# A change to a kernel

A Trainium2 kernel in raw Bass. Each change is traced through the code before it is run; then its result is given, and at the end why.

## The inputs

From the reference program:

~~~python
D_MODEL = 1024
BATCH = 1
SEQ = 256
DEPTH = 2
CHUNK = 64
HEAD_DIM = 64
ROPE_THETA = 10000.0
NORM_EPS = 1e-6
A_GROUPS = 4
A_WIDTH = A_GROUPS * HEAD_DIM
A_BLOCK = 128
B_Q_HEADS = 8
B_KV_HEADS = 2
B_WINDOW = 128
B_WIN_CHUNKS = B_WINDOW // CHUNK
C_HEADS = 4
C_LATENT = 128
C_IDX_HEADS = 4
C_IDX_DIM = 64
C_TOPK_MAX = 256
C_Q_BLOCK = 128
D_GROUPS = 4
D_GROUP_DIM = 64
D_WIDTH = D_GROUPS * D_GROUP_DIM
D_POOL_SIZES = (2, 4, 8, 16)
N_BRANCH = 4
FFN_HIDDEN = ((-(-8 * D_MODEL // 3) + 255) // 256) * 256
IN_SIZES = (
    2 * A_WIDTH,
    B_Q_HEADS * HEAD_DIM,
    B_KV_HEADS * HEAD_DIM,
    B_KV_HEADS * HEAD_DIM,
    C_HEADS * HEAD_DIM,
    C_LATENT,
    C_IDX_HEADS * C_IDX_DIM,
    C_IDX_DIM,
    C_IDX_HEADS,
    D_WIDTH,
    N_BRANCH * D_MODEL,
)
IN_WIDTH = int(sum(IN_SIZES))
kernel_name = 'hybrid_gated_streaming_block'
~~~

The reference program's inputs, by name, type and shape:

~~~text
x: float32 [1, 256, 1024]
positions: int32 [1, 256]
norm_mix: float32 [2, 1024]
w_in: float32 [2, 1024, 6340]
a_v_gain: float32 [2, 256]
a_w_spatial: float32 [2, 4, 128, 128]
a_b_spatial: float32 [2, 4, 128]
a_w_out: float32 [2, 256, 1024]
b_q_gain: float32 [2, 64]
b_k_gain: float32 [2, 64]
b_sinks: float32 [2, 8]
b_w_out: float32 [2, 512, 1024]
c_q_gain: float32 [2, 64]
c_k_gain: float32 [2, 64]
c_latent_gain: float32 [2, 128]
c_w_uk: float32 [2, 128, 64]
c_w_uv: float32 [2, 128, 64]
c_w_out: float32 [2, 256, 1024]
d_w_group: float32 [2, 4, 64, 64]
d_scale: float32 [2, 256]
d_w_out: float32 [2, 256, 1024]
w_o: float32 [2, 1024, 1024]
norm_ffn: float32 [2, 1024]
w_gate_up: float32 [2, 1024, 5632]
w_down: float32 [2, 2816, 1024]
~~~

## The kernel

This version passes the check below. Parts that the changes do not touch are left out, as marked.

~~~python
from contextlib import ExitStack
import numpy as np
import concourse.bass as bass
from concourse import mybir
F32 = mybir.dt.float32
F32R = mybir.dt.float32r
I32 = mybir.dt.int32
ALU = mybir.AluOpType
ACT = mybir.ActivationFunctionType
AX_X = mybir.AxisListType.X
P = 128
D_MODEL = 1024
SEQ = 256
DEPTH = 2
CHUNK = 64
HD = 64
# ... lines 17 to 23 left out
TB = SEQ // P
KT = D_MODEL // P
C_ZA, C_BQ, C_BK, C_BV, C_CQ, C_LAT, C_IQ, C_IK, C_IW, C_ZD, C_ZG = (
    0, 512, 1024, 1152, 1280, 1536, 1664, 1920, 1984, 1988, 2244)
IN_WIDTH = C_ZG + 4 * D_MODEL
N = 512
PIECES = 4
FC = 256
NF = FFN // FC
SCALE = HD ** -0.5
# ... lines 34 to 38 left out
PROJ = [("idx", C_LAT, C_ZD - C_LAT), ("kv", C_BK, N), ("bq", C_BQ, N), ("za", C_ZA, N), ("zd", C_ZD, 256)]
# ... lines 40 to 42 left out
def plan_units():
# ... lines 44 to 47 left out
    for j, (name, _, _) in enumerate(PROJ):
        add(("proj", name), [("in", PROJ[j][1], PROJ[j][2], h) for h in range(2)])
# ... lines 50 to 67 left out
UNITS, FIRST = plan_units()
NU = len(UNITS)
RING = 5
assert NU % RING == 0
SLOT = []
for kind, _, _, k in UNITS:
    SLOT.append(SLOT[-1] if kind == "half" and k == 1 else len(set(SLOT)))
# ... lines 75 to 78 left out
ATTN = [("B", 0, 0), ("B", 0, 1), ("B", 1, 0), ("B", 1, 1), ("C", 0, 0), ("C", 0, 1)]
def turned_blocks(i):
    return 1 if ATTN[i][0] == "B" else ATTN[i][2] + 1
def main_uses():
# ... lines 83 to 85 left out
        for tb in range(TB):
            uses.append(((*name, tb), 2 * pair + tb))
        pair = 1 - pair
    for name, _, _ in PROJ:
        chunk(("proj", name))
# ... lines 91 to 106 left out
def mixer_uses():
    def turned(stage):
        return [((stage, tb, h), (2 + h) if tb == 0 else h) for tb in range(TB) for h in range(2)]
    uses = turned("hT")
# ... lines 111 to 115 left out
    for i, (m, _, tb) in enumerate(ATTN):
# ... lines 117 to 126 left out
        for tb in range(TB):
# ... lines 128 to 132 left out
    for name, bank in uses:
# ... lines 134 to 150 left out
HALVED = 2
# ... lines 152 to 155 left out
    def __init__(self, sem, per_layer, early=0):
        self.sem, self.per_layer, self.early = sem, per_layer, early
    def nth(self, l, n):
        return self.sem, l * self.per_layer + (n + self.early)
def trunk_kernel(nc, x, positions, norm_mix, w_in, a_v_gain, a_w_spatial, a_b_spatial, a_w_out,
# ... lines 161 to 164 left out
    with ExitStack() as ctx:
        def sb(name, shape, dt=F32):
            return ctx.enter_context(nc.sbuf_tensor(name, shape, dt))
        def sem(name):
            return ctx.enter_context(nc.semaphore(name))
        ring_at = -(-nc.sbuf_base // 32) * 32
        w_lo = sb("w_lo", [P, RING, PIECES, N], F32R)
        w_raw = nc.alloc_sbuf_tensor_at("w_raw", [P, RING, PIECES, N], F32, offset=ring_at)
        w_hi = sb("w_hi", [P, RING, PIECES, N], F32R)
        xs = sb("xs", [P, TB, D_MODEL])
        act_hi = sb("act_hi", [P, KT, SEQ], F32R)
        act_lo = sb("act_lo", [P, KT, SEQ], F32R)
# ... lines 177 to 225 left out
        g_mix = sb("g_mix", [P, KT])
# ... lines 227 to 236 left out
        big = ctx.enter_context(nc.psum_tensor("big", [P, 4, N], F32))
        mix = ctx.enter_context(nc.psum_tensor("mix", [P, 4, N], F32))
# ... lines 239 to 243 left out
            return early[-1]
        landed = [signal(f"landed{s}", 16 * sum(dmas_of(u) for u in UNITS[s::RING])) for s in range(RING)]
        gain_in = signal("gain_in", 16)
        params_in = signal("params_in", 16 * N_PARAMS)
        late_params_in = signal("late_params_in", 16 * N_LATE_PARAMS)
        x_in = [[sem(f"x_in{tb}{h}") for h in range(2)] for tb in range(TB)]
        pos_in = sem("pos_in")
        mid_in = signal("mid_in", 32)
        hi_ready = sem("hi_ready")
# ... lines 253 to 258 stand in the diff
        place_free = signal("place_free", NU)
        main_full = [signal(f"main_full{b}", MAIN_PER[b]) for b in range(4)]
        main_drained = [signal_from_1(f"main_drained{b}", MAIN_PER[b]) for b in range(4)]
        mix_full = [signal(f"mix_full{b}", MIX_PER[b]) for b in range(4)]
        mix_drained = [signal_from_1(f"mix_drained{b}", MIX_PER[b]) for b in range(4)]
        squares = {n: signal(f"squares_{n}", 1 if n[0] in "KQ" else 2) for n in NORMS}
        ms_ready = signal("ms_ready", len(NORMS))
        rstd_ready = signal("rstd_ready", len(NORMS))
        scales_ready = signal("scales_ready", 2)
        act_hi_ready = signal("act_hi_ready", 12)
# ... lines 269 to 294 left out
        alone_dve, alone_pe, alone_sp, alone_act = (sem(f"alone_{e}") for e in ("dve", "pe", "sp", "act"))
        def main_bank(*use):
            return MAIN[use][0]
        def mix_bank(*use):
            return MIX[use][0]
# ... lines 300 to 308 left out
        def mix_is_full(l, *use):
            bank, n = MIX[use]
            return mix_full[bank].nth(l, n + 1)
# ... lines 312 to 314 left out
        def mix_is_free(l, *use):
            bank, n = MIX[use]
            return mix_drained[bank].nth(l, n)
        def unit_landed(l, u):
            s = u % RING
            return landed[s].nth(l, 16 * sum(dmas_of(q) for q in UNITS[s:u + 1:RING]))
        def parts_split(l, u, half=1):
            n = l * NU + u + 1
            return n + min(n, HALVED) - (1 - half)
        def high_part(l, u, half=1):
# ... lines 325 to 330 stand in the diff
        def halves_of(l, u):
            return [(0, 0, 2), (1, 2, 4)] if l * NU + u < HALVED else [(1, 0, unit_pieces(u))]
        def unit_pieces(u):
            return PIECES // 2 if UNITS[u][0] == "half" else PIECES
        def unit_cols(u):
            return UNITS[u][2] if UNITS[u][0] == "in" else N
        def splits_in(l, slot):
            if slot >= SLOTS - 2:
                return [(l + 1, slot - SLOTS + 2)] if l + 1 < DEPTH else []
            if slot == AT["wo", 0] + 1:
# ... lines 341 to 343 left out
        def arrived(u):
            return w_raw[:, u % RING, 0:unit_pieces(u), 0:unit_cols(u)]
# ... lines 346 to 349 left out
        def tok(tb):
            return slice(tb * P, (tb + 1) * P)
        def keys(tb):
            return P * (tb + 1)
        def mask_cols(tb):
            return slice(0, P) if tb == 0 else slice(P, P + SEQ)
# ... lines 356 to 383 left out
        def _(sp):
            def load_positions():
                sp.dma_start(pos_i[:], positions[0].rearrange("(t p) -> p t", p=P),
                             allow_slow_non_contiguous=True).then_inc(pos_in, 16)
            def load_tokens(tb, h):
                cols = slice(h * N, (h + 1) * N)
                sp.dma_start(xs[:, tb, cols], x[0, tok(tb), cols]).then_inc(x_in[tb][h], 16)
            def load_unit(l, u):
                kind, a, b, h = UNITS[u]
                s = u % RING
# ... lines 394 to 410 stand in the diff
                    sp.dma_start(dst.rearrange("p (k c) n -> p k (c n)", k=2),
                                 w_out[a][l].rearrange("(k p) n -> p k n", p=P)).then_inc(landed[s].sem, 16)
                elif kind == "half":
                    sp.dma_start(dst[:, 0:2], w_out[a][l, h * P:(h + 1) * P, :].rearrange("p (c n) -> p c n", c=2)
                                 ).then_inc(landed[s].sem, 16)
                elif kind == "out4":
                    sp.dma_start(dst, w_out[a][l, :, b * N:(b + 1) * N].rearrange("(k p) n -> p k n", p=P)
                                 ).then_inc(landed[s].sem, 16)
                elif kind == "wo":
                    sp.dma_start(dst, w_o[l, rows, a * N:(a + 1) * N].rearrange("(k p) n -> p k n", p=P)
                                 ).then_inc(landed[s].sem, 16)
                elif kind == "gu":
                    for half in range(2):
                        c0 = half * FFN + a * FC
                        sp.dma_start(dst[:, :, half * FC:(half + 1) * FC],
                                     w_gate_up[l, rows, c0:c0 + FC].rearrange("(k p) n -> p k n", p=P)
                                     ).then_inc(landed[s].sem, 16)
                else:
                    sp.dma_start(dst.rearrange("p (k c) n -> p k (c n)", k=2),
                                 w_down[l, a * FC:(a + 1) * FC, :].rearrange("(k p) n -> p k n", p=P)
                                 ).then_inc(landed[s].sem, 16)
            def load_gain(l):
                if l == 0:
                    sp.dma_start(gain_rows, norm_mix[0].rearrange("(k p) -> k p", p=P)).then_inc(gain_in.sem, 16)
                    return
                sp.wait_ge(*act_lo_ready.nth(l - 1, 4))
                sp.dma_start(g_mix[:], norm_mix[l].rearrange("(k p) -> p k", p=P),
                             allow_slow_non_contiguous=True).then_inc(gain_in.sem, 16)
            def load_params(l):
# ... lines 440 to 449 left out
                for dst, src in params:
                    sp.dma_start(dst, src, allow_slow_non_contiguous=True).then_inc(params_in.sem, 16)
            def load_late_params(l):
# ... lines 453 to 458 left out
                    (s_grp[:], d_scale[l].rearrange("(a p) -> p a", p=P)),
                    (b_sp[:], a_b_spatial[l].rearrange("g i -> i g")),
                    (g_ffn[:], norm_ffn[l].rearrange("(k p) -> p k", p=P)),
                )
                assert len(params) == N_LATE_PARAMS
                for dst, src in params:
                    sp.dma_start(dst, src, allow_slow_non_contiguous=True).then_inc(late_params_in.sem, 16)
            def load_middle(l):
                sp.wait_ge(*main_is_drained(l, "proj", "kv", 1))
                sp.dma_start(v_mid[0:CHUNK], v_b[CHUNK:P, 0]).then_inc(mid_in.sem, 16)
# ... lines 469 to 478 stand in the diff
                    load_unit(l, u)
                    if (l, u) == (0, RING):
                        load_params(0)
                    if (l, u) == (0, RING + 2):
                        load_late_params(0)
                    if u == FIRST["gate", "A", 1] and l + 1 < DEPTH:
                        load_gain(l + 1)
                    if u == FIRST["gate", "A", 0] + 2:
                        load_middle(l)
            for tb in range(TB):
                for c in range(2):
                    sp.wait_ge(*main_drained[main_bank("dn", c, tb)].nth(DEPTH, 0))
                    cols = slice(c * N, (c + 1) * N)
                    sp.dma_start(out[0, tok(tb), cols], xs[:, tb, cols]).then_inc(stored, 16)
            sp.wait_ge(stored, 2 * TB * 16)
        @block.gpsimd
        def _(pool):
# ... lines 496 to 578 left out
                    if (l, name) == (0, "mix"):
                        averages_of_pools()
                    else:
                        power(l, name)
        @block.scalar
        def _(act):
            def tables():
                act.wait_ge(const_angles, ANGLE_STEPS)
                nc.scalar.activation(sin_t[:, :, 1, :], reduced[:, 0], ACT.Sin).then_inc(const_sin, 1)
                nc.scalar.activation(cos_t[:, :, 0, :], reduced[:, 1], ACT.Sin).then_inc(const_sin, 1)
# ... lines 589 to 594 stand in the diff
                        act.wait_ge(*unit_landed(l, u))
                        nc.scalar.activation(high(u)[:, a:b], arrived(u)[:, a:b], ACT.Copy).then_inc(hi_ready, 1)
            def sum_squares(name, col, src, dst):
                nc.scalar.activation(dst, src, ACT.Square, accum_out=ss[:, NORMS.index(name), col:col + 1]
                                     ).then_inc(squares[name].sem, 1)
            def x_squares(l, name, tb):
                if name == "ffn":
                    for c in range(2):
                        act.wait_ge(*main_is_drained(l, "wo", c, tb))
                else:
                    for h in range(2):
                        act.wait_ge(x_in[tb][h], 16)
                    for c in range(2):
                        act.wait_ge(*main_drained[main_bank("dn", c, tb)].nth(l, 0))
# ... lines 609 to 619 stand in the diff
                for h in halves:
                    act.wait_ge(*mix_is_drained(l, stage, tb, h))
                    nc.scalar.activation(act_hi[:, 4 * h:4 * h + 4, tok(tb)], by4(sq[:, h, :]), ACT.Copy
                                         ).then_inc(act_hi_ready.sem, 1)
            def high_merged(l, tb):
                for h in range(2):
                    act.wait_ge(*mix_is_full(l, "mT", tb, h))
                    nc.scalar.activation(act_hi[:, 4 * h:4 * h + 4, tok(tb)],
                                         by4(mix[:, mix_bank("mT", tb, h), :]), ACT.Copy, scale=0.5
                                         ).then_inc(act_hi_ready.sem, 1)
            def project_out(l, name, tb):
                bank = main_bank("proj", name, tb)
                z = big[:, bank, :]
                r = rstd[:, NORMS.index("mix"), tb:tb + 1]
                drained = main_drained[bank].sem
                act.wait_ge(*main_is_full(l, "proj", name, tb))
                if name == "idx":
                    if tb == 0:
                        act.wait_ge(*rstd_ready.nth(l, NORMS.index("mix") + 1))
                    nc.scalar.activation(lat[:, tb, :], z[:, 0:P], ACT.Copy, scale=r)
                    nc.scalar.activation(heads_a[:, tb, 0:5, :],
                                         z[:, P:P + 5 * HD].rearrange("p (h d) -> p h d", d=HD), ACT.Copy,
                                         scale=r)
                    nc.scalar.activation(idx_w[:, tb, :], z[:, P + 5 * HD:P + 5 * HD + 4], ACT.Copy, scale=r
                                         ).then_inc(drained, 1)
                    act.wait_ge(*main_is_drained(l, "proj", name, tb))
                    sum_squares("lat", tb, lat[:, tb, :], junk[:, tok(tb)])
                elif name == "kv":
                    nc.scalar.activation(heads_b[:, tb, 0:2, :],
                                         z[:, 0:P].rearrange("p (h d) -> p h d", d=HD), ACT.Copy, scale=r)
                    nc.scalar.activation(v_b[:, tb, :], z[:, P:2 * P], ACT.Copy, scale=r)
                    nc.scalar.activation(heads_b[:, tb, 2:6, :],
                                         z[:, 2 * P:4 * P].rearrange("p (h d) -> p h d", d=HD), ACT.Copy,
                                         scale=r).then_inc(drained, 1)
                    act.wait_ge(*main_is_drained(l, "proj", name, tb))
# ... lines 655 to 657 left out
                elif name == "bq":
                    act.wait_ge(*mix_is_full(l, "TI", 1))
                    nc.scalar.activation(heads_a[:, tb, :, :], z.rearrange("p (h d) -> p h d", d=HD),
                                         ACT.Copy, scale=r).then_inc(drained, 1)
                    act.wait_ge(*main_is_drained(l, "proj", name, tb))
# ... lines 663 to 665 left out
                elif name == "za":
                    nc.scalar.activation(za[:, tb, :], z, ACT.Copy, scale=r).then_inc(drained, 1)
                    act.wait_ge(*main_is_drained(l, "proj", name, tb))
                    nc.scalar.activation(merged[:, tb, 0:N], za[:, tb, :], ACT.Square,
                                         scale=float(np.sqrt(GELU_A))).then_inc(za_squared.sem, 1)
                else:
                    nc.scalar.activation(zd[:, tb, :], z[:, 0:256], ACT.Copy, scale=r).then_inc(drained, 1)
            def drain(l, dst, *use, src=None, func=ACT.Copy, scale=1.0):
                act.wait_ge(*mix_is_full(l, *use))
                nc.scalar.activation(dst, mix[:, mix_bank(*use), :] if src is None else src, func, scale=scale
                                     ).then_inc(mix_drained[mix_bank(*use)].sem, 1)
            def drain_pairs(l, name, first, banks, last_cols=N):
                for k in range(banks):
                    n = last_cols if k == banks - 1 else N
                    drain(l, qk_t[:, first + 2 * k:first + 2 * k + n // SEQ, :], *((name, k) if name != "TC" else (name,)),
                          src=mix[:, mix_bank(*((name, k) if name != "TC" else (name,))), 0:n].rearrange("p (a t) -> p a t", t=SEQ))
            def gate_tanh(l, b, c, tb):
                bank = main_bank("gate", b, c, tb)
# ... lines 684 to 687 left out
                elif c == 0 and tb == 0:
                    act.wait_ge(*scales_ready.nth(l, 1))
                nc.scalar.activation(gates[:, tb, c, :], big[:, bank, :], ACT.Tanh, scale=rs_half[:, 0, tb:tb + 1]
                                     ).then_inc(main_drained[bank].sem, 1)
            def exps(l, i):
                _, _, tb = ATTN[i]
                act.wait_ge(*row_max.nth(l, i + 1))
                if i > 0:
                    act.wait_ge(*mix_is_full(l, "T", i - 1, turned_blocks(i - 1) - 1))
# ... lines 697 to 710 left out
            def y_high(l, dst, scale, *use, n=None):
                act.wait_ge(*mix_is_full(l, *use))
                src = mix[:, mix_bank(*use), :] if n is None else mix[:, mix_bank(*use), 0:n]
                return nc.scalar.activation(dst, src.rearrange("p (k t) -> p k t", k=2), ACT.Copy, scale=scale)
            def steps(l, s):
                for j, (name, _, _) in enumerate(PROJ):
# ... lines 717 to 719 left out
                if s == PE_AT["wT"]:
                    drain(l, spatial_t[:], "wT", src=by4(mix[:, mix_bank("wT"), :]))
                if s == PE_AT["latT"]:
                    drain(l, lat_t[:], "latT", src=mix[:, mix_bank("latT"), 0:SEQ])
                if s == PE_AT["TI"]:
                    drain_pairs(l, "TI", 0, 2, SEQ)
                if s == PE_AT["kv"]:
                    kv = mix[:, mix_bank("kv"), 0:2 * P].rearrange("p (t v d) -> p t v d", t=TB, v=2)
                    act.wait_ge(*mix_is_full(l, "kv"))
                    nc.scalar.activation(heads_c[:, :, 0, :], kv[:, :, 0, :], ACT.Copy)
                    drain(l, v_c[:], "kv", src=kv[:, :, 1, :])
# ... lines 731 to 734 left out
                for tb in range(TB):
                    if s == PE_AT[f"idx{tb}"]:
                        if tb == 1:
                            act.wait_ge(*indexed.nth(l, 1))
                        for odd in range(2):
                            drain(l, logits[:, odd::2, 0:keys(tb)], "idx", tb, odd,
                                  src=score_view(mix_bank("idx", tb, odd), tb), func=ACT.Relu, scale=SCALE * 0.5)
# ... lines 742 to 755 left out
                if s == PE_AT["TQ"]:
                    for kv in range(2):
                        bank = mix_bank("TQ", kv)
                        drain(l, chunked_queries(kv).rearrange("p (c a q) -> p a c q", a=2, q=CHUNK), "TQ", kv,
                              src=mix[:, bank, :].rearrange("p (a c q) -> p a c q", a=2, q=CHUNK))
# ... lines 761 to 767 left out
                if s == PE_AT["mixed"]:
                    drain(l, mixed[:], "mixed", src=mix[:, mix_bank("mixed"), :].rearrange("p (a t) -> p a t", a=2))
                if s == PE_AT["yaT"]:
                    y_high(l, y_ac_hi[:], 0.5, "yaT").then_inc(y_hi.sem, 1)
                if s == PE_AT["ydT"]:
                    for odd in range(2):
                        part = slice(HD * odd, HD * odd + HD)
                        act.wait_ge(*mix_is_full(l, "ydT", odd))
                        for a in range(2):
                            e = nc.scalar.activation(y_d_hi[part, a, :],
                                                     mix[part, mix_bank("ydT", odd), a * SEQ:(a + 1) * SEQ],
                                                     ACT.Copy, scale=s_grp[part, a:a + 1])
                    e.then_inc(y_hi.sem, 1)
                for i, (m, kv, tb) in enumerate(ATTN):
                    if s == T_AT[i]:
                        for k in range(turned_blocks(i)):
                            drain(l, probs_t[:, k], "T", i, k, src=by4(mix[:, mix_bank("T", i, k), :]))
                    if s == Y_AT[i]:
# ... lines 786 to 788 left out
                        y_high(l, hi[:, k0:k0 + 2, tok(tb)], 1.0, "Y", i, n=2 * P).then_inc(y_hi.sem, 1)
# ... lines 790 to 793 left out
                for f in range(NF):
                    if s == EVICT_AT[f]:
                        for tb in range(TB):
                            act.wait_ge(*mix_is_full(l, "hid", f, tb))
                            nc.scalar.activation(y_h_hi[:, 2 * (f % 2):2 * (f % 2) + 2, tok(tb)],
                                                 mix[:, mix_bank("hid", f, tb), 0:FC].rearrange("p (k t) -> p k t", k=2),
                                                 ACT.Copy).then_inc(hid_hi.sem, 1)
                    if s == HID_AT[f]:
                        for tb in range(TB):
                            if f == 0 and tb == 0:
                                act.wait_ge(*scales_ready.nth(l, 2))
                            act.wait_ge(*mix_is_full(l, "gu", f, tb))
                            if f >= 2:
                                act.wait_ge(*mix_is_drained(l, "gu", f - 2, tb))
                            nc.scalar.activation(gates[:, tb, 0, FC * (f % 2):FC * (f % 2) + FC],
                                                 mix[:, mix_bank("gu", f, tb), 0:FC], ACT.Tanh,
# ... lines 810 to 815 stand in the diff
                    first_gained(0, 0)
                    first_gained(1, 0)
                    split(0, 0, 1)
                    first_gained(0, 1)
                    first_gained(1, 1)
                    split(0, 1, 1)
                    x_squares(0, "mix", 0)
                for s in range(SLOTS):
                    if s in STEPS_FIRST or (l, s) == (0, 2):
                        steps(l, s)
# ... lines 826 to 847 left out
                if l + 1 < DEPTH:
                    for tb in range(TB):
                        high_gained(l + 1, "hT", tb)
                        x_squares(l + 1, "mix", tb)
        @block.vector
        def _(dve):
# ... lines 854 to 875 left out
            def gain_half(l, stage, tb, h):
                gain = g_mix if stage == "hT" else g_ffn
                dve.wait_ge(*mix_is_full(l, stage, tb, h))
                if tb == 1:
                    dve.wait_ge(*gained_low(l, stage, 0, h))
                bank = mix_bank(stage, tb, h)
                nc.vector.tensor_tensor(by4(sq[:, h, :]), by4(mix[:, bank, :]),
                                        over_tokens(gain[:, 4 * h:4 * h + 4]), ALU.mult
                                        ).then_inc(mix_drained[bank].sem, 1)
            def gain_low(l, stage, tb, h):
                dve.wait_ge(*act_hi_ready.nth(l, (0 if stage == "hT" else 8) + 2 * tb + h + 1))
                nc.vector.tensor_tensor(act_lo[:, 4 * h:4 * h + 4, tok(tb)], by4(sq[:, h, :]),
                                        act_hi[:, 4 * h:4 * h + 4, tok(tb)].bitcast(F32), ALU.subtract
                                        ).then_inc(act_lo_ready.sem, 1)
            def first_low(tb, h):
                bank = mix_bank("hT", tb, h)
                dve.wait_ge(*act_hi_ready.nth(0, 2 * h + tb + 1))
# ... lines 893 to 899 stand in the diff
            def split_high(u):
                dve.wait_ge(first_in[u], 16)
                nc.vector.tensor_copy(high(u)[:, 0:2], arrived(u)[:, 0:2]).then_inc(first_high, 1)
            def gained(l, stage, tb):
                for h in range(2):
                    gain_half(l, stage, tb, h)
                for h in range(2):
                    gain_low(l, stage, tb, h)
            def averages_centred():
                dve.wait_ge(const_pool, POOL_CONSTS)
# ... lines 910 to 912 left out
            def merged_low(l, tb):
                for h in range(2):
                    bank = mix_bank("mT", tb, h)
                    dve.wait_ge(*act_hi_ready.nth(l, 4 + 2 * tb + h + 1))
                    nc.vector.scalar_tensor_tensor(out=act_lo[:, 4 * h:4 * h + 4, tok(tb)], in0=by4(mix[:, bank, :]),
                                                   scalar=0.5, in1=act_hi[:, 4 * h:4 * h + 4, tok(tb)].bitcast(F32),
                                                   op0=ALU.mult, op1=ALU.subtract
                                                   ).then_inc(mix_drained[bank].sem, 1)
            def mean_square(l, name, src, width):
                nc.vector.tensor_scalar(ms[:, NORMS.index(name), 0:NORM_WIDTH[name]], src, 1.0 / width, EPS,
# ... lines 923 to 941 left out
            def norm_heads(l, name, tile, tb, gains):
# ... lines 943 to 946 left out
                for h0, h1, g in gains:
                    last = nc.vector.tensor_tensor(tile[:, tb, h0:h1], tile[:, tb, h0:h1],
                                                   g_head[:, g:g + 1, :].to_broadcast([P, h1 - h0, HD]), ALU.mult)
                step(l, last)
            def rope(l, kind, tile, out_tile, tb, heads, places, last):
# ... lines 952 to 959 left out
                for n, (h0, h1, copies, at) in enumerate(places):
                    for k in range(copies):
                        dst = out_tile[:, tb, at + k:at + k + copies * (h1 - h0 - 1) + 1:copies, :]
                        ins = nc.vector.tensor_tensor(dst, tile[:, tb, h0:h1], rope_t[:, h0:h1], ALU.add)
                if last:
                    ins.then_inc(roped[kind].sem, 1)
                    dve.wait_ge(*roped[kind].nth(l, 1))
# ... lines 967 to 983 left out
            def top_k(l, tb, rounds):
                acc = mask_c[:, mask_cols(tb)]
                for _ in rounds:
# ... lines 987 to 1008 left out
            def gated(l):
                dve.wait_ge(*mix_is_full(l, "spatial"))
                bank = mix_bank("spatial")
                for g in range(A_GROUPS):
                    cols = slice(g * HD, (g + 1) * HD)
# ... lines 1014 to 1018 left out
            def softmax_in(l, i):
                m, kv, tb = ATTN[i]
                for odd in range(2):
                    dve.wait_ge(*mix_is_full(l, "S", i, odd))
# ... lines 1023 to 1069 left out
            def merge(l, b, c, tb):
                bank = main_bank("out", b, c, tb)
                dst = merged[:, tb, c * N:(c + 1) * N]
                dve.wait_ge(*main_is_full(l, "out", b, c, tb))
                dve.wait_ge(*main_is_drained(l, "gate", b, c, tb))
                t = dst if b == BRANCHES[0] else gates[:, tb, c, :]
                nc.vector.scalar_tensor_tensor(out=t, in0=gates[:, tb, c, :], scalar=1.0, in1=big[:, bank, :],
# ... lines 1077 to 1082 left out
                nc.vector.tensor_tensor(dst, dst, t, ALU.add).then_inc(main_drained[bank].sem, 1)
            merges = [0]
            def add_residual(l, *use):
                _, c, tb = use
                bank = main_bank(*use)
                dst = xs[:, tb, c * N:(c + 1) * N]
                dve.wait_ge(*main_is_full(l, *use))
                nc.vector.tensor_tensor(dst, big[:, bank, :], dst, ALU.add).then_inc(main_drained[bank].sem, 1)
            def hidden(l, f, tb):
                bank = mix_bank("gu", f, tb)
                cols = slice(FC * (f % 2), FC * (f % 2) + FC)
                h = gates[:, tb, 1, cols]
                dve.wait_ge(*ffn_tanh.nth(l, 2 * f + tb + 1))
                if f >= 2:
                    dve.wait_ge(*mix_is_full(l, "hid", f - 2, tb))
# ... lines 1098 to 1101 left out
            def hidden_low(l, f, tb):
                bank = mix_bank("hid", f, tb)
                k = slice(2 * (f % 2), 2 * (f % 2) + 2)
                dve.wait_ge(*hid_hi.nth(l, 2 * f + tb + 1))
                nc.vector.tensor_tensor(y_h_lo[:, k, tok(tb)], mix[:, bank, 0:FC].rearrange("p (k t) -> p k t", k=2),
                                        y_h_hi[:, k, tok(tb)].bitcast(F32), ALU.subtract
                                        ).then_inc(mix_drained[bank].sem, 1)
            def steps(l, s):
# ... lines 1110 to 1126 left out
                for tb in range(TB):
                    if s == 2 + tb + (1 if l == 0 else 0):
                        if l == 0:
                            dve.wait_ge(const_sin, 4)
                        dve.wait_ge(*main_is_drained(l, "proj", "idx", tb))
# ... lines 1132 to 1148 left out
                if s == 12:
# ... lines 1150 to 1157 left out
                    dve.wait_ge(*mix_is_full(l, "TQ", 1))
# ... lines 1159 to 1175 left out
                if s == PE_AT["ydT"]:
                    dve.wait_ge(*y_hi.nth(l, 2))
                    for odd in range(2):
                        part = slice(HD * odd, HD * odd + HD)
# ... lines 1180 to 1194 left out
                for i, (m, kv, tb) in enumerate(ATTN):
                    if s == Y_AT[i]:
                        k0 = 2 * kv if m == "B" else 0
                        hi, lo = Y[m]
                        y_low(l, 3 + i, hi[:, k0:k0 + 2, tok(tb)], lo[:, k0:k0 + 2, tok(tb)], 1.0, "Y", i, cols=2 * P)
# ... lines 1200 to 1228 left out
            for l in range(DEPTH):
                count[0] = merges[0] = 0
                if l == 0:
                    dve.wait_ge(gain_turned, 1)
                    nc.vector.tensor_copy(g_mix[:], big[:, 2, 0:KT]).then_inc(gain_placed, 1)
# ... lines 1234 to 1273 left out
                for tb in range(TB):
                    for c in range(2):
                        add_residual(l, "dn", c, tb)
                    if l + 1 < DEPTH:
                        gained(l + 1, "hT", tb)
        @block.tensor
        def _(pe):
            def segment(l, use, parts, tb, hi, lo, releases, first=True, last=True, needs=()):
                bank = main_bank(*use) if use in MAIN else None
                if bank is not None:
                    dst, full = big[:, bank, :], main_full[bank].sem
                    if first:
                        pe.wait_ge(*main_is_free(l, *use))
                else:
                    bank = mix_bank(*use)
                    dst, full = mix[:, bank, :], mix_full[bank].sem
# ... lines 1290 to 1292 left out
                for n, (u, piece, k) in enumerate(parts):
# ... lines 1294 to 1300 left out
                    xh, xl = hi[:, k, tok(tb)], lo[:, k, tok(tb)]
                    wh, wl = w_hi[:, u % RING, piece, 0:w], w_lo[:, u % RING, piece, 0:w]
                    end = last and n == len(parts) - 1
                    ins = nc.tensor.matmul(dst[:, 0:w], xh, wh, start=first and n == 0, stop=False)
                    if n == 0 and -1 in releases:
                        ins.then_inc(place_free.sem, 1)
                    nc.tensor.matmul(dst[:, 0:w], xh, wl, start=False, stop=False)
                    ins = nc.tensor.matmul(dst[:, 0:w], xl, wh, start=False, stop=end)
                    if end:
                        ins.then_inc(full, 1)
                    elif n in releases:
                        ins.then_inc(place_free.sem, 1)
            def first_products(half, kind):
                bank = main_bank("proj", PROJ[0][0], 0)
                _, a, b = halves_of(0, 0)[half]
                if kind == 0:
                    if half == 0:
                        pe.wait_ge(*main_is_free(0, "proj", PROJ[0][0], 0))
                        pe.wait_ge(*act_hi_ready.nth(0, 1))
                    pe.wait_ge(*high_part(0, 0, half))
                elif kind == 1:
                    pe.wait_ge(*low_part(0, 0, half))
                elif half == 0:
                    pe.wait_ge(*gained_low(0, "hT", 0, 0))
                for k in range(a, b):
                    nc.tensor.matmul(big[:, bank, 0:unit_cols(0)], (act_lo if kind == 2 else act_hi)[:, k, tok(0)],
                                     (w_lo if kind == 1 else w_hi)[:, 0, k, 0:unit_cols(0)],
                                     start=kind == 0 and k == 0, stop=False)
            def turn(l, stage, tb, halves=range(2)):
                src = merged if stage == "mT" else xs
                for h in halves:
                    bank = mix_bank(stage, tb, h)
                    if stage == "hT":
                        pe.wait_ge(x_in[tb][h], 16)
                    if stage == "mT":
                        pe.wait_ge(*main_is_drained(l, "out", BRANCHES[-1], h, tb))
                    elif stage == "h2T":
                        pe.wait_ge(*main_is_drained(l, "wo", h, tb))
                    else:
                        pe.wait_ge(*main_drained[main_bank("dn", h, tb)].nth(l, 0))
# ... lines 1341 to 1348 stand in the diff
                    use = (name, k) if name != "TC" else (name,)
                    bank = mix_bank(*use)
                    pe.wait_ge(*mix_is_free(l, *use))
                    for p in range(2 * k, min(2 * k + 2, pairs)):
                        for tb in range(TB):
                            ins = nc.tensor.transpose(
                                mix[:, bank, (p % 2) * SEQ + tb * P:(p % 2) * SEQ + (tb + 1) * P],
                                tile[:, tb, 2 * p:2 * p + 2, :].rearrange("p h d -> p (h d)"), ident[:])
                    ins.then_inc(mix_full[bank].sem, 1)
            def scores(l, uses, tb, q_pair, k_pair):
                for odd in range(2):
                    pe.wait_ge(*mix_is_free(l, *uses, odd))
                for a in range(2):
                    for odd in range(2):
                        bank, half = mix_bank(*uses, odd), slice(HD * odd, HD * odd + HD)
                        ins = nc.tensor.matmul(score_view(bank, tb)[:, a, :], qk_t[half, q_pair + a, tok(tb)],
# ... lines 1365 to 1367 left out
            def attention(l, s):
                for i, (m, kv, tb) in enumerate(ATTN):
                    if s == Y_AT[i]:
# ... lines 1371 to 1373 left out
                        if m == "B":
# ... lines 1375 to 1377 left out
                            for cc in range(2):
                                n, cols = chunk_keys(tb, cc), slice(kv * HD, (kv + 1) * HD)
                                v = v_mid[:, cols] if (tb, cc) == (1, 0) else v_b[0:n, tb, cols]
                                for odd in range(2):
                                    dst = mix[HD * odd:HD * odd + HD, bank, 0:2 * P].rearrange("p (a t) -> p a t", a=2)
                                    ins = nc.tensor.matmul(
                                        dst[:, :, cc * CHUNK:(cc + 1) * CHUNK], v,
# ... lines 1385 to 1396 left out
                for i, (m, kv, tb) in enumerate(ATTN):
                    if s == S_AT[i]:
# ... lines 1399 to 1403 left out
                        for cc in range(2):
                            c = 2 * tb + cc
                            for odd in range(2):
                                half = slice(HD * odd, HD * odd + HD)
                                bank = mix_bank("S", i, odd)
                                dst = mix[:, bank, cc * P:(cc + 1) * P].rearrange("p (d k) -> p d k", d=2)
# ... lines 1410 to 1414 left out
                                ins = nc.tensor.matmul(dst, chunked_queries(kv)[half, c * P:(c + 1) * P], window,
# ... lines 1416 to 1430 left out
            def steps(l, s):
# ... lines 1432 to 1448 left out
                if s == PE_AT["kv"]:
# ... lines 1450 to 1452 left out
                    for tb in range(TB):
                        ins = nc.tensor.matmul(mix[:, bank, tb * P:(tb + 1) * P], lat_t[:, tok(tb)],
# ... lines 1455 to 1465 left out
                if s == PE_AT["mixed"]:
# ... lines 1467 to 1469 left out
                    for tb in range(TB):
                        pe.wait_ge(*main_is_drained(l, "proj", "zd", tb))
                    pe.wait_ge(*mix_is_free(l, "mixed"))
                    for a in range(2):
                        c0 = a * SEQ
                        for odd in range(2):
                            g, part = 2 * a + odd, slice(HD * odd, HD * odd + HD)
                            nc.tensor.matmul(mix[part, bank, c0:c0 + SEQ], zd[:, 0, g * HD:(g + 1) * HD],
                                             pool_a[:, g, :], start=True, stop=False)
                        for odd in range(2):
                            g, part = 2 * a + odd, slice(HD * odd, HD * odd + HD)
# ... lines 1481 to 1483 left out
                if s == PE_AT["ydT"]:
# ... lines 1485 to 1487 left out
                    for a in range(2):
                        for odd in range(2):
                            part, bank = slice(HD * odd, HD * odd + HD), mix_bank("ydT", odd)
# ... lines 1491 to 1500 left out
                if s == PE_AT["spatial"]:
# ... lines 1502 to 1505 left out
                    for g in range(A_GROUPS):
                        dst = mix[:, bank, :].rearrange("p (t c) -> p t c", t=TB)[:, :, g * HD:(g + 1) * HD]
                        ins = nc.tensor.matmul(dst, spatial_t[:, g, :], merged[:, :, N + g * HD:N + (g + 1) * HD],
# ... lines 1509 to 1523 left out
            def chunk(l, use, unit, tb, carried):
                parts = [(unit + h, piece, 4 * h + piece) for h in range(2) for piece in range(PIECES)]
                segment(l, (*use, tb), parts, tb, act_hi, act_lo,
                        ({-1} if tb == 0 and carried else set()) | ({PIECES - 1} if tb == 1 else set()))
            pe.wait_ge(warm_in, 1)
            zeros = rope_t[:].rearrange("p h d -> p (h d)")
            def products_of_zeros(n):
                for _ in range(n):
                    nc.tensor.matmul(big[:, 3, 0:SEQ], zeros[:, 0:P], zeros[:, 0:SEQ], start=True, stop=True)
# ... lines 1533 to 1535 left out
            nc.tensor.matmul(big[:, 2, 0:KT], gain_rows, ident[0:KT, 0:KT], start=True, stop=True).then_inc(gain_turned, 1)
            for l in range(DEPTH):
                def project_first(l, block, h, pieces=range(PIECES)):
                    pe.wait_ge(*gained_low(l, "hT", block, h))
                    releases = {PIECES - 1} if (h, block) == (0, 1) else set()
                    if l > 0 and (h, block) == (0, 0):
                        releases = {-1}
                    segment(l, ("proj", PROJ[0][0], block), [(h, piece, 4 * h + piece) for piece in pieces],
                            block, act_hi, act_lo, releases, first=h == 0, last=h == 1 and PIECES - 1 in pieces)
                if l == 0:
                    turn(l, "hT", 0, [0])
                    products_of_zeros(2)
                    turn(l, "hT", 1, [0])
                    for half, kind in ((0, 0), (0, 1), (0, 2), (1, 0)):
                        first_products(half, kind)
                    for tb in range(TB):
                        turn(l, "hT", tb, [1])
                    for half, kind in ((1, 2), (1, 1)):
                        first_products(half, kind)
# ... lines 1555 to 1557 left out
                    for _, a, b in halves_of(0, 1):
                        for tb in range(TB):
                            project_first(l, tb, 1, range(a, b))
                else:
                    project_first(l, 0, 0)
                    turn(l, "hT", 1)
# ... lines 1564 to 1568 left out
                for j, (name, _, _) in enumerate(PROJ):
                    for tb in range(TB):
                        if j > 0:
                            steps(l, 2 * j + tb)
                            chunk(l, ("proj", name), 2 * j, tb, True)
                for b in BRANCHES:
# ... lines 1575 to 1580 left out
                    if OUT_K[b] == 2:
                        unit = FIRST["out", b]
                        halves = UNITS[unit][0] == "half"
# ... lines 1584 to 1586 left out
                        elif b == "D":
# ... lines 1588 to 1608 left out
                def wo(l, c, tb):
                    parts = [(u0 + 2 * c + h, piece, 4 * h + piece) for h in range(2) for piece in range(PIECES)]
                    releases = {(0, 0): {-1}, (0, 1): set(), (1, 0): {PIECES - 1}, (1, 1): {-1, PIECES - 1}}[tb, c]
                    needs = {PIECES * h: mix_is_drained(l, "mT", tb, h) for h in range(2)} if c == 0 else {}
                    segment(l, ("wo", c, tb), parts, tb, act_hi, act_lo, releases, needs=needs)
# ... lines 1614 to 1619 left out
                def gate_up(l, f, tb, halves=(0, 1)):
                    unit = FIRST["gu", f]
                    for h in halves:
                        parts = [(unit + h, piece, 4 * h + piece) for piece in range(PIECES)]
# ... lines 1624 to 1626 left out
                        if tb == 1 and h == 0:
                            releases = {PIECES - 1}
                        needs = {0: act_lo_ready.nth(l, 4 + 2 * tb + h + 1)} if f == 0 else {}
                        segment(l, ("gu", f, tb), parts, tb, act_hi, act_lo, releases, first=h == 0, last=h == 1,
# ... lines 1631 to 1670 left out
                if l + 1 < DEPTH:
                    turn(l + 1, "hT", 0)
                down(l, NF - 1, [1])
_INS = ['x', 'positions', 'norm_mix', 'w_in', 'a_v_gain', 'a_w_spatial', 'a_b_spatial', 'a_w_out',
# ... lines 1675 to 1677 left out
def kernel(**inputs):
# ... lines 1679 to 1682 left out
    for name in _INS:
        a = np.ascontiguousarray(inputs[name])
        arrays[f"in_{name}"] = a
        args.append(nc.dram_tensor(f"in_{name}", a.shape, mybir.dt.from_np(a.dtype), kind="ExternalInput").ap())
    args.append(nc.dram_tensor("out_y", (1, SEQ, D_MODEL), F32, kind="ExternalOutput").ap())
# ... lines 1688 to 1690 left out
~~~

## The check

Each version is built for the chip and then run in the instruction-level simulator with its race detector on. The run must end, and the outputs must be finite and agree with the reference within bounds. A version can fail by a data race, a semaphore race, a deadlock, NaN or inf, wrong values, a read of memory that it has not written, or a refusal by the build. The simulator fills memory that was never written with NaN and refuses most reads of bytes that still belong to an earlier tile. The race detector takes semaphore waits and drains, with what follows from them, as order. Queue order serves between TensorE's matmuls and transposes, except in the row-tile case below; on another engine it does not order a compute instruction's write after an earlier compute instruction's read, whatever the distance. It also counts as data races, when nothing orders them, two engines on one PSUM bank and 32-partition quadrant, reads included; two matmuls from different row tiles of one tiling mode into one bank and quadrant; and two Pool instructions in which different Q7 cores both read or both write the same 16 partitions, the cores being counted from each operand's start partition. A wait on an engine's compute instruction covers its earlier compute instructions. Most reads of SBUF or PSUM bytes last written under another tensor's name are refused, padding included.

## Change 1, to the kernel above

~~~diff
--- before.py
+++ after.py
@@ -253,6 +253,7 @@
         lo_ready = sem("lo_ready")
         first_in = [sem(f"first_in{u}") for u in range(HALVED)]
         first_high = sem("first_high")
+        first_turned = sem("first_turned")
         gain_turned = sem("gain_turned")
         gain_placed = sem("gain_placed")
         warm_in = sem("warm_in")
@@ -325,6 +326,10 @@
             return (hi_ready if half else first_high), l * NU + u + 1
         def low_part(l, u, half=1):
             return lo_ready, parts_split(l, u, half)
+        def turned_at(l, stage, tb, h, j):
+            if (l, stage, tb, h) == (0, "hT", 0, 0) and j >= 2:
+                return big[:, main_bank("proj", PROJ[0][0], 1), (j - 2) * P:(j - 1) * P]
+            return mix[:, mix_bank(stage, tb, h), j * P:(j + 1) * P]
         def gained_low(l, stage, tb, h):
             n = 2 * h + tb if (l, stage) == (0, "hT") else 2 * tb + h
             return act_lo_ready.nth(l, (0 if stage == "hT" else 4) + n + 1)
@@ -394,17 +399,7 @@
                 sp.wait_ge(*place_free.nth(l, u + 1)).then_inc(alone_sp, 1)
                 rows = slice(h * PIECES * P, (h + 1) * PIECES * P)
                 dst = w_raw[:, s]
-                if l == 0 and u < HALVED:
-                    for half, k in ((0, slice(0, 2)), (1, slice(2, 4))):
-                        sp.dma_start(dst[:, k, 0:b], w_in[l, rows, a:a + b].rearrange("(k p) n -> p k n", p=P)[:, k]
-                                     ).then_inc(first_in[u] if half == 0 else landed[s].sem, 16)
-                        if (u, half) == (0, 0):
-                            load_tokens(1, 0)
-                        elif (u, half) == (0, 1):
-                            for tb in range(TB):
-                                load_tokens(tb, 1)
-                            load_positions()
-                elif kind == "in":
+                if kind == "in":
                     sp.dma_start(dst[:, :, 0:b], w_in[l, rows, a:a + b].rearrange("(k p) n -> p k n", p=P)
                                  ).then_inc(landed[s].sem, 16)
                 elif kind == "out2":
@@ -469,10 +464,14 @@
                 sp.dma_start(v_mid[CHUNK:P], v_b[0:CHUNK, 1]).then_inc(mid_in.sem, 16)
             load_tokens(0, 0)
             load_gain(0)
+            load_tokens(1, 0)
+            for tb in range(TB):
+                load_tokens(tb, 1)
+            load_positions()
             for l in range(DEPTH):
-                load_unit(l, 0)
-                load_unit(l, 1)
                 if l > 0:
+                    load_unit(l, 0)
+                    load_unit(l, 1)
                     load_params(l)
                     load_late_params(l)
                 for u in range(2, NU):
@@ -589,6 +588,12 @@
                 act.wait_ge(const_sin, 2)
                 nc.scalar.activation(sin_t[:, :, 0, :], sin_t[:, :, 1, :], ACT.Copy, scale=-1.0).then_inc(const_sin, 1)
                 nc.scalar.activation(cos_t[:, :, 1, :], cos_t[:, :, 0, :], ACT.Copy).then_inc(const_sin, 1)
+            def load_first(u):
+                _, a, b, h = UNITS[u]
+                rows = slice(h * PIECES * P, (h + 1) * PIECES * P)
+                for half, k in ((0, slice(0, 2)), (1, slice(2, 4))):
+                    act.dma_start(w_raw[:, u, k, 0:b], w_in[0, rows, a:a + b].rearrange("(k p) n -> p k n", p=P)[:, k]
+                                  ).then_inc(first_in[u] if half == 0 else landed[u].sem, 16)
             def split(l, u, only=None):
                 for half, a, b in halves_of(l, u):
                     if only in (None, half):
@@ -609,11 +614,13 @@
                 spare = gates[:, tb] if (l, name) == (0, "mix") else (logits, probs)[tb][:]
                 sum_squares(name, tb, xs[:, tb, :], spare.rearrange("p h k -> p (h k)"))
             def first_gained(tb, h):
-                bank = mix_bank("hT", tb, h)
-                act.wait_ge(*mix_is_full(0, "hT", tb, h))
                 for j in range(4):
                     k = 4 * h + j
-                    e = nc.scalar.activation(act_hi[:, k, tok(tb)], mix[:, bank, j * P:(j + 1) * P], ACT.Copy,
+                    if (tb, h, j) == (0, 0, 0):
+                        act.wait_ge(first_turned, 1)
+                    elif j == (2 if (tb, h) == (0, 0) else 0):
+                        act.wait_ge(*mix_is_full(0, "hT", tb, h))
+                    e = nc.scalar.activation(act_hi[:, k, tok(tb)], turned_at(0, "hT", tb, h, j), ACT.Copy,
                                              scale=g_mix[:, k:k + 1])
                 e.then_inc(act_hi_ready.sem, 1)
             def high_gained(l, stage, tb, halves=range(2)):
@@ -810,6 +817,8 @@
                                                  scale=rs_half[:, 1, tb:tb + 1]).then_inc(ffn_tanh.sem, 1)
             for l in range(DEPTH):
                 if l == 0:
+                    for u in range(HALVED):
+                        load_first(u)
                     act.wait_ge(warm_in, 1)
                     nc.scalar.activation(act_spare[:], rope_t[:, 0, 0:1], ACT.Copy).then_inc(alone_act, 1)
                     act.wait_ge(gain_placed, 1)
@@ -893,7 +902,7 @@
                 for j in range(4):
                     k = 4 * h + j
                     ins = nc.vector.scalar_tensor_tensor(
-                        out=act_lo[:, k, tok(tb)], in0=mix[:, bank, j * P:(j + 1) * P], scalar=g_mix[:, k:k + 1],
+                        out=act_lo[:, k, tok(tb)], in0=turned_at(0, "hT", tb, h, j), scalar=g_mix[:, k:k + 1],
                         in1=act_hi[:, k, tok(tb)].bitcast(F32), op0=ALU.mult, op1=ALU.subtract)
                 ins.then_inc(act_lo_ready.sem, 1)
                 dve.wait_ge(*gained_low(0, "hT", tb, h)).then_inc(mix_drained[bank].sem, 1)
@@ -1341,8 +1350,10 @@
                     pe.wait_ge(*mix_is_free(l, stage, tb, h))
                     for j in range(4):
                         k = 4 * h + j
-                        ins = nc.tensor.transpose(mix[:, bank, j * P:(j + 1) * P], src[:, tb, k * P:(k + 1) * P],
+                        ins = nc.tensor.transpose(turned_at(l, stage, tb, h, j), src[:, tb, k * P:(k + 1) * P],
                                                   ident[:])
+                        if (l, stage, tb, h, j) == (0, "hT", 0, 0, 1):
+                            ins.then_inc(first_turned, 1)
                     ins.then_inc(mix_full[bank].sem, 1)
             def turn_pairs(l, name, first, tile, pairs):
                 for k in range((pairs + 1) // 2):
~~~

### Trace

1. The hunks in order.
- New semaphore `first_turned`.
- New helper `turned_at`: for (0,"hT",0,0) with j=2,3 it returns `big` bank of ("proj","idx",1), columns 0:128 and 128:256; otherwise the old `mix` slice.
- `load_unit` loses its branch for units 0 and 1 of layer 0, which also issued `load_tokens(1,0)`, both `load_tokens(tb,1)` and `load_positions`.
- SP issues those loads after `load_gain(0)`, and issues units 0 and 1 only for l>0.
- New `load_first(u)` on the Activation queue: `w_raw` places 0 and 1, semaphores `first_in[u]` and `landed[u]`.
- `first_gained`: reads through `turned_at`, waits split between `first_turned` and `mix_full`.
- ACT calls `load_first` before `warm_in`.
- `first_low`: `in0` through `turned_at`.
- `turn`: destination through `turned_at`, and an increment of `first_turned` at j=1.

2. `first_turned`: one increment, on the j=1 transpose of (0,"hT",0,0), and one wait, `act.wait_ge(first_turned, 1)`. No second increment can meet it. TensorE completes in program order, so j=0 is covered by j=1. ACT then reads `mix` columns 0:128 and 128:256.

3. ACT's four reads for (0,0): j=0 waits for `first_turned`, j=1 adds nothing, j=2 waits for `mix_is_full(0,"hT",0,0)`, j=3 adds nothing. `ins` after the loop is the j=3 transpose, so `mix_full` covers the writes into `big`. For (1,0), (0,1) and (1,1) the wait falls at j=0 on `mix_full`, as before.

4. Does ACT collide with PE in one bank while it reads j=0,1 early? `mixer_uses` puts tb=0, h=0 in `mix` bank 2. While ACT reads it, PE may write j=2,3, which now go to `big`. After that come `products_of_zeros(2)` in `big` bank 3 and `turn(0,"hT",1,[0])` in `mix` bank 0. None touches `mix` bank 2. When ACT reads `big`, `mix_full` has passed, so the transposes there are complete. No shared bank arises so far.

5. Which `big` bank does `turned_at` take? Uses get `2 * pair + tb`, and idx is the first name in PROJ; the line that starts `pair` is left out. With pair 0 the bank is 1, and `first_products` works in bank 0. With pair 1 it would be bank 3, which the zero products overwrite. The printed fixed scratch uses, `big[:, 2, 0:KT]` and `big[:, 3, 0:SEQ]`, lie in the other pair if pair starts at 0. Nothing printed shows a start of 1, so bank 1 is carried forward, with this left as a residue.

6. Who else touches `big` bank 1? Before: no printed access; the gain product and its DVE copy use bank 2. After: the first user is `project_first(0, 1, 0, ...)`, whose opening matmul has `start=True`. Could it overwrite the turned blocks before ACT or DVE has read them? `main_is_free` is no guard on a first use. But `project_first` begins with `pe.wait_ge(*gained_low(l, "hT", block, h))`. For block 1, h 0: n = 2*0+1 = 1, so it asks for `act_lo_ready.nth(0, 2)`, DVE's second increment. DVE increments it once per `first_low`, and (0,0) is the first in that numbering. The second increment therefore means that the reads of (0,0) by DVE are complete. DVE itself waited for `act_hi_ready` 1, raised by ACT's j=3 read, whose earlier reads are covered. The exact calls in lines 1555 to 1557 are left out, but `project_first` carries the wait itself. `first_products` names tb 0 and stays in bank 0.

7. Written bits: the transposes leave bits set in bank 1. The first projection there spans 452 columns (1988-1536) with `start=True`, which by the Trainium skill's PSUM page clears the bank's bits for the quadrants and overwrites. All 128 partitions are written, so no stale sum is added.

8. DVE's `first_low(0,0)`: `scalar_tensor_tensor` with one tensor input in PSUM (`big` or `mix`) and the other, `act_hi`, in SBUF, which is legal. It waits for `act_hi_ready` 1, by which time ACT has left both banks and goes on to `mix` bank 0. PE may be writing `big` bank 0, another bank. The release of `mix` bank 2 still follows `gained_low(0,"hT",0,0)`.

9. Later layers: `turned_at` tests l, stage, tb and h, so l=1 "hT", "mT" and "h2T" get the old slice. `gain_half` and `merged_low` read `mix` directly, which agrees. The accounting of `mix_full` is unchanged: one increment per turn.

10. `load_first`: u=0 writes `w_raw[:, 0, 0:2, 0:452]` with `first_in[0]`, then `w_raw[:, 0, 2:4, 0:452]` with `landed[0]`. u=1 takes rows 512 to 1023, place 1. Same shapes, rows and increments as the removed branch, so each `landed[u]` still gets 16, and `unit_landed(0,0)` asks for what it did.

11. The removed block held a wait: `sp.wait_ge(*place_free.nth(l, u + 1))`. Does ACT need it? Places 0 and 1 at l=0 have no printed earlier tenant; `w_lo` shares their bytes but is written only after the split. The initial state of `place_free` is left out; SP only waits on it, so its increments are not lost. `alone_sp` loses two increments, and no printed wait uses it. Unit 2 still waits for value 3, as before.

12. Could SP's unit 5 meet ACT's unit 0 on `landed[0]` or in the bytes? Unit 5 waits for a PE release of place 0, `{PIECES - 1}` at (h, block) = (0,1), which follows products of both halves. `high_part` waits on `hi_ready`, raised by ACT's `split(0,0,1)` after `unit_landed`; the other half goes through `first_high` after `first_in`. Both DMAs had fully landed by then. The two queues' increments of `landed[0]` are thus ordered. For unit 1 and unit 6 the pattern is the same.

13. SP's token and position loads: `x_in[0][0]`, `x_in[1][0]`, `x_in[0][1]`, `x_in[1][1]` get 16 each, once, and `pos_in` 16 once. Nothing is loaded twice, since the old calls left with the branch. Layer 1 still loads units 0 and 1 and then the params.

14. Cycles: ACT issues its DMAs before any wait. PE adds no wait. ACT's new wait needs only transposes that depend on `x_in[0][0]` and trivially open waits. A DMA from Activation is HWDGE, plain and without a cast, which the skill's DMA page allows.

15. Weighing: the riskiest new access is the pair of blocks in `big` bank 1, overwritten by the idx projection of block 1. The `gained_low(l, "hT", block, h)` wait closes it. The unseen start of `pair` and the unseen state of `place_free` remain as small doubts. The forecast is a pass.

Verdict before the run: it passes the check (chance of passing: 82 in 100).

### Result

The version passed the check. It also gave the right result on a Trainium2 chip.

## Why change 1 passed

A near version failed with a data race:

~~~text
PsumBankConflict: PSUM bank conflict (core 0): Activation READ(mix) and the earlier PE WRITE(mix) both use PSUM bank 6, partitions 0-31, and nothing orders them: the earlier instruction is PE instruction #8 and engine Activation is only synchronized with PE instructions through #5.
Prior Instruction I-3310 :  PE Matmult out=[dt.float32@mix_set+1408:[[2048, 128], [1, 128]]] in=[dt.float32@ident_set:[[128, 128], [1, 128]], dt.float32@xs_set+384:[[2048, 128], [1, 128]]] start_tensor_calc=True stop_tensor_calc=True is_transpose=True tile_size=(128, 128) tile_position=(0, 0)  update:S[mix_full2]++1
[cut]
~~~

From that version to this one (the hunks that bear on the fault; one other is left out):

~~~diff
--- before.py
+++ after.py
@@ -327,4 +327,8 @@
         def low_part(l, u, half=1):
             return lo_ready, parts_split(l, u, half)
+        def turned_at(l, stage, tb, h, j):
+            if (l, stage, tb, h) == (0, "hT", 0, 0) and j >= 2:
+                return big[:, main_bank("proj", PROJ[0][0], 1), (j - 2) * P:(j - 1) * P]
+            return mix[:, mix_bank(stage, tb, h), j * P:(j + 1) * P]
         def gained_low(l, stage, tb, h):
             n = 2 * h + tb if (l, stage) == (0, "hT") else 2 * tb + h
@@ -611,12 +615,11 @@
                 sum_squares(name, tb, xs[:, tb, :], spare.rearrange("p h k -> p (h k)"))
             def first_gained(tb, h):
-                bank = mix_bank("hT", tb, h)
                 for j in range(4):
                     k = 4 * h + j
-                    if (tb, h) == (0, 0) and j < 3:
-                        act.wait_ge(first_turned, j + 1)
-                    elif j == 3 or j == 0:
+                    if (tb, h, j) == (0, 0, 0):
+                        act.wait_ge(first_turned, 1)
+                    elif j == (2 if (tb, h) == (0, 0) else 0):
                         act.wait_ge(*mix_is_full(0, "hT", tb, h))
-                    e = nc.scalar.activation(act_hi[:, k, tok(tb)], mix[:, bank, j * P:(j + 1) * P], ACT.Copy,
+                    e = nc.scalar.activation(act_hi[:, k, tok(tb)], turned_at(0, "hT", tb, h, j), ACT.Copy,
                                              scale=g_mix[:, k:k + 1])
                 e.then_inc(act_hi_ready.sem, 1)
@@ -1348,7 +1351,7 @@
                     for j in range(4):
                         k = 4 * h + j
-                        ins = nc.tensor.transpose(mix[:, bank, j * P:(j + 1) * P], src[:, tb, k * P:(k + 1) * P],
+                        ins = nc.tensor.transpose(turned_at(l, stage, tb, h, j), src[:, tb, k * P:(k + 1) * P],
                                                   ident[:])
-                        if (l, stage, tb, h) == (0, "hT", 0, 0) and j < 3:
+                        if (l, stage, tb, h, j) == (0, "hT", 0, 0, 1):
                             ins.then_inc(first_turned, 1)
                     ins.then_inc(mix_full[bank].sem, 1)
~~~

The easiest place to break is the early start of `first_gained(0, 0)`: ACT now reads turned blocks after `act.wait_ge(first_turned, 1)`, before the whole turn is done. That is safe only if TensorE writes no more into the bank that ACT is reading. `turned_at` ensures it: for (0,"hT",0,0) and `j >= 2` it returns a slice of `big`, so after the j=1 transpose, which increments `first_turned`, that turn leaves the `mix` bank alone. The reads of `big` wait for `mix_is_full(0, "hT", 0, 0)`, raised by the j=3 transpose.

The near version kept all four blocks in one `mix` bank and let ACT start each of the first three on `first_turned` `j + 1`. Its message shows PE instruction #8 writing mix+1408 = 2*512 + 3*128, which is `mix` bank 2, block j=3, with `xs_set+384` as source, while ACT was synchronized only through #5. Taking #5 to #8 as the four transposes, the ACT read is likely block j=0.

The rule is in the check's text and the PSUM page: two engines on one bank and quadrant collide, whichever columns they touch. In `big`, `project_first` cannot overwrite the blocks early, because `gained_low(0, "hT", 1, 0)` asks for the DVE's second increment of `act_lo_ready`, which comes after the DVE's first four reads.

The trace in hindsight. The forecast was right. Steps 4 and 6 decided it: the first on the bank that ACT reads early, the second on the reuse of `big`.

Step 4's bank 2 agrees with the message's `mix_full2` and offset 1408. Step 6's second increment recounts: n = 2*0+1, plus 1, with no offset for "hT". Step 7's 452 is 1988-1536.

One sentence of step 11 is inexact: the `place_free` wait is not in the removed branch but above it, and it stays in `load_unit`; what layer 0 loses is the two calls that passed through it. Step 5 rested on a guess, since the line that starts `pair` is left out; the pass supports bank 1, because `products_of_zeros(2)` writes bank 3 right after that turn, with no printed wait, and would have met ACT's reads there. Step 11 left open the initial `place_free`; the pass settles that ACT's loads without that wait are accepted.

To carry over. When a consumer on another engine is let in before a group of PSUM writes ends, check that the producer's remaining writes go to another bank or another 32-partition quadrant, or wait for the consumer's reads, since disjoint columns do not help, and that a bank they move to is not overwritten before its readers finish.
